# A change to a kernel

A Trainium2 kernel in raw Bass. Each change is traced through the code before it is run; then its result is given, and at the end why.

## The inputs

From the reference program:

~~~python
D_MODEL = 1024
BATCH = 1
SEQ = 2048
DEPTH = 1
CHUNK = 64
N_META = 16
HEAD_DIM = 64
N_Q_HEADS = 16
N_KV_HEADS = 2
Q_PER_KV = N_Q_HEADS // N_KV_HEADS
ATTN_WIDTH = N_Q_HEADS * HEAD_DIM
KV_WIDTH = N_KV_HEADS * HEAD_DIM
WINDOW = 128
WINDOW_CHUNKS = WINDOW // CHUNK
ROT_DIM = HEAD_DIM // 4
ROPE_THETA = 500000.0
POOL_WINDOWS = (2, 4, 8, 16)
N_POOL_GROUPS = len(POOL_WINDOWS)
POOL_WIDTH = D_MODEL
POOL_GROUP_DIM = POOL_WIDTH // N_POOL_GROUPS
MIX_WIDTH = ATTN_WIDTH + POOL_WIDTH
SPLIT_SIZES = (ATTN_WIDTH, KV_WIDTH, KV_WIDTH, ATTN_WIDTH, POOL_WIDTH, POOL_WIDTH)
IN_WIDTH = sum(SPLIT_SIZES)
SPLIT_POINTS = tuple(int(s) for s in np.cumsum(SPLIT_SIZES)[:-1])
EPS = 1e-6
NEG_INF = -1e30
kernel_name = "hymba_swa_sink_pool_hybrid"
_drawn_inputs = setup_inputs
def setup_inputs(seed: int = 0) -> dict:
    key = jax.random.key(seed)
    ks = jax.random.split(key, 9)
    f32 = jnp.float32
    x = jax.random.normal(ks[0], (BATCH, SEQ, D_MODEL), f32)
    meta_tokens = jax.random.normal(ks[1], (N_META, D_MODEL), f32)
    norm_gain = 1.0 + 0.02 * jax.random.normal(ks[2], (DEPTH, D_MODEL), f32)
    w_in = jax.random.normal(ks[3], (DEPTH, D_MODEL, IN_WIDTH), f32) * (D_MODEL ** -0.5)
    attn_sinks = jax.random.normal(ks[4], (DEPTH, N_Q_HEADS), f32)
    w_pool = jax.random.normal(ks[5], (DEPTH, N_POOL_GROUPS, POOL_GROUP_DIM, POOL_GROUP_DIM), f32) * (POOL_GROUP_DIM ** -0.5)
    pool_scale = 1.0 + 0.1 * jax.random.normal(ks[6], (DEPTH, POOL_WIDTH), f32)
    w_out = jax.random.normal(ks[7], (DEPTH, MIX_WIDTH, D_MODEL), f32) * (MIX_WIDTH ** -0.5)
    final_norm_gain = 1.0 + 0.02 * jax.random.normal(ks[8], (D_MODEL,), f32)
    return {"x": x, "meta_tokens": meta_tokens, "norm_gain": norm_gain, "w_in": w_in,
            "attn_sinks": attn_sinks, "w_pool": w_pool, "pool_scale": pool_scale,
            "w_out": w_out, "final_norm_gain": final_norm_gain}
def setup_inputs(seed=0):
    import zlib
    import numpy as np
    out = dict(_drawn_inputs(seed))
    spreads = {}
    factors = {'meta_tokens': 2.77, 'norm_gain': 5.472, 'attn_sinks': 8.0, 'final_norm_gain': 2.996}
    for name, (base, spread) in spreads.items():
        noise = np.random.default_rng([zlib.crc32(name.encode()), seed]).standard_normal(out[name].shape)
        drawn = base * np.exp(spread * noise) if base else spread * noise
        out[name] = jnp.asarray(drawn.astype(out[name].dtype))
    for name, factor in factors.items():
        out[name] = (out[name] * factor).astype(out[name].dtype)
    return out
~~~

## The kernel

This version passes the check below. Parts that the changes do not touch are left out, as marked.

~~~python
from contextlib import ExitStack
import numpy as np
import concourse.bass as bass
from concourse import mybir
F32 = mybir.dt.float32
F32R = mybir.dt.float32r
ACT = mybir.ActivationFunctionType
ALU = mybir.AluOpType
AXX = mybir.AxisListType.X
P = 128
D = 1024
KT = D // P
SEQ = 2048
META = 16
CH = 64
HD = 64
HALVES = 2
TOK = SEQ // HALVES
NTT = TOK // P
NCH = TOK // CH
TB = 512
NTB = TOK // TB
HT = 8
PT = 8
NG = 4
KEYS = META + 2 * CH
# ... lines 27 to 32 stand in the diff
GROUP_BLOCKS = 6
B_BLOCKS = NG * GROUP_BLOCKS
C_STEPS = HT + PT
TG = 2
TPG = NTT // TG
C_BLOCKS = TG * C_STEPS
BLOCKS = A_TILES + B_BLOCKS + C_BLOCKS
USES = A_TILES + B_BLOCKS
FREES = HT + 4 * NG
def build(nc, x, meta, wa, wb, wp, wo, gain_n, gain_f, consts, ident_d, rot, rot_meta, out):
    ctx = ExitStack()
    with ctx:
# ... lines 45 to 49 left out
        def place(name, shape, dt=F32):
            size = 4 * int(np.prod(shape[1:]))
            offset = cursor[0]
            cursor[0] += (size + 31) // 32 * 32
            return at(offset, name, shape, dt), offset
        zh, zh_at = place("zh", [P, NTT, KT, P], F32R)
        zl, zl_at = place("zl", [P, NTT, KT, P], F32R)
        rows_in = [at(offset + 4 * TPG * D, name, [P, TPG, D]) for name, offset in (("rows0", zh_at), ("rows1", zl_at))]
        gates, g_at = place("gates", [P, HT, TOK])
        rows = [rows_in[0], at(g_at, "rows1_out", [P, TPG, D])]
        meta_rows = at(g_at, "meta_rows", [META, D])
# ... lines 61 to 68 stand in the diff
        sin_t = at(pool_at + 4096, "sin_t", [P, TOK])
        gainn = at(pool_at + 8192, "gainn", [P, D])
        swapped = at(pool_at + 12288, "swapped", [P, TOK])
        junk = at(pool_at + 12288, "junk", [P, D])
        r_at = cursor[0]
        pth, pth_at = place("pth", [P, 2, TB], F32R)
        ptl, _ = place("ptl", [P, 2, TB], F32R)
        probs = at(pth_at, "probs", [P, 4, 2 * KEYS])
        ptm, _ = place("ptm", [P, TB], F32R)
        qh, _ = place("qh", [P, HT * CH], F32R)
        ql, _ = place("ql", [P, HT * CH], F32R)
        kmask, _ = place("kmask", [P, 2, CH])
        km, _ = place("km", [P, META])
        kms, _ = place("kms", [P, META])
# ... lines 83 to 88 stand in the diff
        ubuf, u_at = place("ubuf", [P, PRE + TOK])
        rotsrc = at(u_at, "rotsrc", [P, TOK])
        gsh = at(u_at, "gsh", [P, 2, TB], F32R)
        wsum, wsum_at = place("wsum", [P, META + TOK])
        gsl = at(wsum_at, "gsl", [P, 2, TB], F32R)
        vtok, vtok_at = place("vtok", [P, NTT, P])
        gainf = at(vtok_at, "gainf", [P, D])
        kh, _ = place("kh", [P, 2, KPITCH], F32R)
        kl, _ = place("kl", [P, 2, KPITCH], F32R)
        vh, _ = place("vh", [P, 4, HD], F32R)
        vl, _ = place("vl", [P, 4, HD], F32R)
        vmeta, _ = place("vmeta", [P, P], F32R)
        ident, _ = place("ident", [P, P])
        halo, _ = place("halo", [P, PT, META])
        zm, _ = place("zm", [P, KT, 2, META], F32R)
        cst, _ = place("cst", [P, 32])
        rotm, _ = place("rotm", [P, 2, META])
# ... lines 106 to 113 stand in the diff
        ssq, std, rstd = small[:, 0:4], small[:, 4:8], small[:, 8:12]
        epst = small[:, 12:13]
        nsinks = stat[:, 64:72]
        ps = ctx.enter_context(nc.psum_tensor("ps", [P, 8, TB], F32))
        OB, SPARE, PB = 4, 5, (6, 7)
        def sem(name):
            return ctx.enter_context(nc.semaphore(name))
        ident_in = sem("ident_in")
        const_in = sem("const_in")
        meta_in = sem("meta_in")
        gn_first, gn_in = sem("gn_first"), sem("gn_in")
        gf_in = sem("gf_in")
        rot_tab = sem("rot_tab")
        x_first = [sem(f"x_first{i}") for i in range(4)]
        x_in = [sem(f"x_in{i}") for i in range(4)]
        res_in = sem("res_in")
        w_in = [sem(f"w_in{i}") for i in range(2)]
        out_last = sem("out_last")
        out_done = [sem(f"out_done{i}") for i in range(TG)]
        zm_step = sem("zm_step")
        z_ssq, z_std, z_rstd, z_norm, z_t, z_hi, z_lo = (sem("z_" + n) for n in ("ssq", "std", "rstd", "norm", "t", "hi", "lo"))
        w_hi, w_lo, c_used = sem("w_hi"), sem("w_lo"), sem("c_used")
        pb_done = [sem(f"pb_done{i}") for i in range(2)]
        pb_free = [sem(f"pb_free{i}") for i in range(2)]
# ... lines 138 to 144 stand in the diff
        d_sum, d_rcp, p_ready, t_done = sem("d_sum"), sem("d_rcp"), sem("p_ready"), sem("t_done")
        pt_hi, pt_lo = sem("pt_hi"), sem("pt_lo")
        o_done, o_gate = sem("o_done"), sem("o_gate")
        qs_hi, qs_lo, ks_m, ks_hi, qs_ready = sem("qs_hi"), sem("qs_lo"), sem("ks_m"), sem("ks_hi"), sem("qs_ready")
        vw_hi, vw_lo = sem("vw_hi"), sem("vw_lo")
        u_in, u_sum, u_pool, u_hi, u_lo, u_halo = (sem("u_" + n) for n in ("in", "sum", "pool", "hi", "lo", "halo"))
        gs_hi, gs_lo, gs_first = sem("gs_hi"), sem("gs_lo"), sem("gs_first")
        c_done, h_add = sem("c_done"), sem("h_add")
        f_ssq, f_std, f_rstd, f_out = sem("f_ssq"), sem("f_std"), sem("f_rstd"), sem("f_out")
        zero_r = sem("zero_r")
        eps_r = sem("eps_r")
        psc_r = sem("psc_r")
        def block_a(h, a):
            return BLOCKS * h + a
        def block_b(h, g, r):
            return BLOCKS * h + A_TILES + GROUP_BLOCKS * g + r
# ... lines 161 to 189 left out
        def size_b(r):
            return SMALL if r >= 4 else 1024
        block = ctx.enter_context(nc.Block())
        @block.sync
        def _(sp):
# ... lines 195 to 205 left out
            for h in range(HALVES):
# ... lines 207 to 212 left out
                with sp.Fori(0, NG) as g:
                    for r in range(4):
                        load(block_b(h, g, r), r % 2, wb[g, r])
                    for r in range(2):
                        load(block_b(h, g, 4 + r), r, wp[g, r], SMALL)
                for tg in range(TG):
                    with sp.Fori(0, C_STEPS // 2) as i:
                        for slot in range(2):
                            load(block_c(h, tg, 2 * i + slot), slot, wo[2 * i + slot])
            for t in range(TPG):
                sp.wait_ge(f_out, NTT * (HALVES - 1) + TPG + t + 1)
                sp.dma_start(out[HALVES - 1, TPG + t], rows[1][:, t, :]).then_inc(out_last, 16)
            sp.wait_ge(out_last, 16 * TPG)
# ... lines 226 to 236 stand in the diff
            def load_tables(h):
                gp.dma_start(cos_t[:, :], rot[h, 0]).then_inc(rot_tab, 16)
                gp.dma_start(sin_t[:, :], rot[h, 1]).then_inc(rot_tab, 16)
            def store_rows(h, tg):
                with pool.Fori(0, TPG) as t:
                    pool.wait_ge(f_out, NTT * h + TPG * tg + t + 1)
                    gp.dma_start(out[h, TPG * tg + t], rows[tg][:, t, :]).then_inc(out_done[tg], 16)
            for h in range(HALVES):
                for t in range(4, NTT):
                    pool.wait_ge(z_t, NTT * h + t - 4 + 1)
# ... lines 247 to 254 stand in the diff
                def times_cos(r):
                    settle(pool)
                    pool.wait_ge(rot_sw, r + 1)
                    gp.tensor_tensor(rotsrc[:, :], rotsrc[:, :], cos_t[:, :], ALU.mult).then_inc(rot_cos, 1)
                times_cos((1 + HT) * h)
                if h == 0:
                    pool.wait_ge(km_sw, 1)
                    gp.tensor_tensor(km[:, :], km[:, :], rotm[:, 0, :], ALU.mult).then_inc(km_chain, 1)
                    gp.tensor_tensor(kms[:, :], kms[:, :], rotm[:, 1, :], ALU.mult).then_inc(km_chain, 1)
                    pool.wait_ge(km_chain, 2)
                    gp.tensor_tensor(km[:, :], km[:, :], kms[:, :], ALU.add).then_inc(km_chain, 1)
                    pool.wait_ge(km_chain, 3)
                    pool.wait_ge(zero_r, 1)
                    pool.wait_ge(s_done, 1)
                    for kv in range(2):
                        gp.tensor_tensor(kmm[:, kv, :], km[:, :], cst[:, kv:kv + 1].to_broadcast([P, META]), ALU.mult).then_inc(km_chain, 1)
                    pool.wait_ge(km_chain, 5)
                    gp.tensor_copy(kh[:, 0, META0:KPITCH].rearrange("p (k t) -> p k t", t=META), kmm[:, :, :]).then_inc(km_chain, 1)
                    pool.wait_ge(km_chain, 6)
                    gp.tensor_tensor(kl[:, 0, META0:KPITCH].rearrange("p (k t) -> p k t", t=META), kmm[:, :, :],
                                     kh[:, 0, META0:KPITCH].bitcast(F32).rearrange("p (k t) -> p k t", t=META), ALU.subtract).then_inc(km_done, 1)
                    pool.wait_ge(m_ev, 2)
# ... lines 277 to 282 stand in the diff
                gp.memset(ubuf[:, 0:PRE - META], 0.0).then_inc(u_halo, 1)
                with pool.Fori(0, NCH // 2) as pair:
                    for slot in range(2):
                        n = NCH * h + 2 * pair + slot
# ... lines 287 to 290 left out
                        gp.tensor_tensor(kmask[:, :, :], qk[:, c, 0:1, :].to_broadcast([P, 2, CH]),
                                         cst[:, 0:2].unsqueeze(2).to_broadcast([P, 2, CH]), ALU.mult).then_inc(ks_m, 1)
                        gp.tensor_copy(qh[:, :].rearrange("p (j t) -> p j t", t=CH), qk[:, c, 1:1 + HT, :]).then_inc(qs_hi, 1)
                        settle(pool)
                        pool.wait_ge(ks_m, n + 1)
                        gp.tensor_copy(kh[:, :, keys], kmask[:, :, :]).then_inc(ks_hi, 1)
                        settle(pool)
                        pool.wait_ge(qs_hi, n + 1)
                        gp.tensor_tensor(ql[:, :].rearrange("p (j t) -> p j t", t=CH), qk[:, c, 1:1 + HT, :],
                                         qh[:, :].bitcast(F32).rearrange("p (j t) -> p j t", t=CH), ALU.subtract).then_inc(qs_lo, 1)
# ... lines 301 to 326 left out
        def _(act):
            sc = nc.scalar
            def split_hi(h, pos, slot, size=1024):
# ... lines 330 to 336 left out
                sc.activation(wh[:, slot, 0:size], wraw[:, slot, 0:size], ACT.Copy).then_inc(w_hi, 1)
            def square(src, junk, acc):
                return sc.activation(junk, src, ACT.Square, scale=1.0 / 32.0, accum_out=acc)
            def z_head(h, t):
                if h == 0 and t < 4:
                    act.wait_ge(x_first[t], 16)
                else:
                    act.wait_ge(x_in[t % 4], 16 * (2 * h + t // 4))
                square(xr[:, t % 4, :], junk[:, :], ssq[:, t % 4:t % 4 + 1]).then_inc(z_ssq, 1)
                act.wait_ge(z_ssq, NTT * h + t + 1)
                sc.activation(std[:, t % 4:t % 4 + 1], ssq[:, t % 4:t % 4 + 1], ACT.Sqrt, bias=epst).then_inc(z_std, 1)
            def z_tail(h, t):
                act.wait_ge(z_t, NTT * h + t + 1)
                sc.activation(zh[:, t, :, :].rearrange("p k t -> p (k t)"),
                              ps[:, z_bank(t):z_bank(t) + 2, :].rearrange("p b n -> p (b n)"), ACT.Copy).then_inc(z_hi, 1)
            def final_stats(h, t, spill=junk[:, :]):
                k = NTT * h + t
                act.wait_ge(h_add, k + 1)
# ... lines 355 to 360 stand in the diff
                    sc.activation(f_sd[:, 3:4], epst, ACT.Sqrt)
                    z_head(0, 0)
# ... lines 363 to 379 stand in the diff
                def to_rotary(h, a, r):
                    for tb in range(NTB):
                        act.wait_ge(pb_done[tb], use_a(h, a) + 1)
                        if tb == 0:
                            act.wait_ge(rot_done, r)
                        i = sc.activation(rotsrc[:, tb * TB:tb * TB + TB], ps[:, PB[tb], :], ACT.Copy)
                        i.then_inc(rot_in, 1)
                def copy_v(h, tb):
                    act.wait_ge(pb_done[1], use_a(h, 0) + tb + 1)
                    sc.activation(wsum[:, tb * TB:tb * TB + TB], ps[:, PB[1], :], ACT.Copy).then_inc(v_in, 1)
                def copy_k(h, tb):
                    act.wait_ge(pb_done[0], use_a(h, 0) + tb + 1)
                    sc.activation(rotsrc[:, tb * TB:tb * TB + TB], ps[:, PB[0], :], ACT.Copy).then_inc(rot_in, 1)
                z_head(h, 4)
                z_head(h, 5)
                split_hi(h, 1, 1)
# ... lines 396 to 401 stand in the diff
                    z_tail(h, t)
# ... lines 403 to 413 stand in the diff
                        final_stats(h - 1, t, ps[:, 2:4, :].rearrange("p b n -> p (b n)"))
                    act.wait_ge(f_out, NTT * h)
                act.wait_ge(v_t, h + 1)
                sc.activation(vtok[:, :, :].rearrange("p m f -> p (m f)"), ps[:, 0:2, :].rearrange("p b n -> p (b n)"), ACT.Copy).then_inc(v_tok, 1)
                if h == 0:
                    act.wait_ge(vm_t, 1)
                    sc.activation(vmeta[0:32, :], ps[0:32, SPARE, 0:P], ACT.Copy)
                    sc.activation(vmeta[32:64, :], ps[0:32, SPARE, 0:P], ACT.Copy).then_inc(vm_hi, 1)
                def tanh(use, tb):
                    act.wait_ge(pb_done[tb], use + 1)
                    sc.activation(wsum[:, tb * TB:tb * TB + TB], ps[:, PB[tb], :], ACT.Tanh, scale=0.5).then_inc(tanh_r, 1)
# ... lines 425 to 430 left out
                with act.Fori(0, NG) as g:
                    for sub in range(4):
# ... lines 433 to 441 left out
                        sc.activation(esink, sarg, ACT.Exp).then_inc(s_exp, 1)
                        if sub in (1, 2):
                            ut = PT * h + 2 * g + sub - 1
                            act.wait_ge(u_pool, ut + 1)
                            sc.activation(plh[:, sub - 1, :], wsum[:, META:META + TOK], ACT.Copy).then_inc(u_hi, 1)
                        def copy_out(tb):
                            if sub < 2:
                                act.wait_ge(pb_done[tb], use_b(h, g, sub) + 1)
                                if tb == 0:
                                    act.wait_ge(u_halo, (1 + PT) * h + 1 + 2 * g + sub + h)
                                sc.activation(ubuf[:, PRE + tb * TB:PRE + tb * TB + TB], ps[:, PB[tb], :], ACT.Copy).then_inc(u_in, 1)
                            else:
                                if sub == 2 and tb == 0:
# ... lines 455 to 460 stand in the diff
                        sc.activation(vh[lo_p:hi_p, 0:4:3, :], vtok[lo_p:hi_p, 2 * g + sub // 2, :].rearrange("p (k d) -> p k d", k=2),
                                      ACT.Copy).then_inc(vw_hi, 1)
                        act.wait_ge(t_done, n + 1)
                        for kv in range(2):
                            sc.activation(pth[:, kv, :], ps[:, kv, :], ACT.Copy).then_inc(pt_hi, 1)
                        sc.activation(ptm[0:32, :], ps[0:32, 2, :], ACT.Copy).then_inc(pt_hi, 1)
                        sc.activation(ptm[64:96, :], ps[0:32, 2, :], ACT.Copy).then_inc(pt_hi, 1)
# ... lines 468 to 470 left out
                def gated_hi(tg, e, slot):
                    slot_free_c(act, h, tg, e)
                    sc.activation(gsh[:, slot, :], gates[:, e, tg * TB:tg * TB + TB], ACT.Copy).then_inc(gs_hi, 1)
                act.wait_ge(o_gate, NCH * h + NCH // TG + CREDIT)
                sc.activation(gsh[:, 0, :], gates[:, 0, 0:TB], ACT.Copy).then_inc(gs_hi, 1)
# ... lines 476 to 478 left out
                for tg in range(TG):
                    last_group = h + 1 == HALVES and tg + 1 == TG
# ... lines 481 to 502 left out
        def _(dve):
            ve = nc.vector
            def split_lo(b, slot, size=1024):
                dve.wait_ge(w_hi, b + 1)
                ve.tensor_tensor(wl[:, slot, 0:size], wraw[:, slot, 0:size], wh[:, slot, 0:size].bitcast(F32), ALU.subtract).then_inc(w_lo, 1)
# ... lines 508 to 512 left out
            def z_head(h, t):
                i = t % 4
                dve.wait_ge(z_std, NTT * h + t + 1)
                ve.reciprocal(rstd[:, i:i + 1], std[:, i:i + 1]).then_inc(z_rstd, 1)
                dve.wait_ge(z_rstd, NTT * h + t + 1)
                ve.scalar_tensor_tensor(xr[:, i, :], xr[:, i, :], rstd[:, i:i + 1], gainn[:, :], ALU.mult, ALU.mult).then_inc(z_norm, 1)
            def z_tail(h, t):
                dve.wait_ge(z_hi, NTT * h + t + 1)
                ve.tensor_tensor(zl[:, t, :, :].rearrange("p k t -> p (k t)"),
                                 ps[:, z_bank(t):z_bank(t) + 2, :].rearrange("p b n -> p (b n)"),
                                 zh[:, t, :, :].rearrange("p k t -> p (k t)").bitcast(F32), ALU.subtract).then_inc(z_lo, 1)
            def final_rows(h, t):
                k = NTT * h + t
                i = t % 4
                dve.wait_ge(f_std, k + 1)
                ve.reciprocal(f_rs[:, i:i + 1], f_sd[:, i:i + 1]).then_inc(f_rstd, 1)
                dve.wait_ge(f_rstd, k + 1)
                row = rows[t // TPG][:, t % TPG, :]
                ve.scalar_tensor_tensor(row, row, f_rs[:, i:i + 1], gainf[:, :], ALU.mult, ALU.mult).then_inc(f_out, 1)
            dve.wait_ge(gn_first, 16)
            z_head(0, 0)
# ... lines 534 to 541 stand in the diff
            dve.wait_ge(zm_step, 2)
            ve.reciprocal(f_rs[0:META, 0:1], f_sd[0:META, 0:1]).then_inc(zm_step, 1)
            dve.wait_ge(zm_step, 3)
            ve.scalar_tensor_tensor(meta_rows[:, :], meta_rows[:, :], f_rs[0:META, 0:1], gainn[0:META, :], ALU.mult, ALU.mult).then_inc(zm_step, 1)
            dve.wait_ge(const_in, 32)
# ... lines 547 to 554 stand in the diff
                        z_tail(h, t)
                SWAP = [(i + 8) % 16 if i < 16 else i for i in range(32)]
                def swap(r):
                    dve.wait_ge(rot_in, 2 * r + 2)
                    hold()
# ... lines 560 to 562 left out
                def rotate(r, dst):
                    dve.wait_ge(rot_sin, r + 1)
                    dve.wait_ge(rot_cos, r + 1)
                    hold()
                    ve.tensor_tensor(dst, rotsrc[:, :].rearrange("p (c t) -> p c t", t=CH),
# ... lines 568 to 574 stand in the diff
                z_head(h, 4)
                z_head(h, 5)
# ... lines 577 to 596 stand in the diff
                else:
                    dve.wait_ge(out_done[1], 16 * TPG * h)
                with dve.Fori(0, HT) as j:
                    split_lo(block_a(h, 3 + 2 * j), 1)
                    swap((1 + HT) * h + 1 + j)
                    split_lo(block_a(h, 4 + 2 * j), 0)
                    rotate((1 + HT) * h + 1 + j, qk[:, :, 1 + j, :])
                    for tb in range(NTB):
                        silu(gates[:, j, tb * TB:tb * TB + TB], use_a(h, 3 + 2 * j), (2 * HT + 2 * PT) * h + 2 * j + tb + 1, tb)
                with dve.Fori(0, NG) as g:
                    for sub in range(4):
# ... lines 608 to 616 left out
                        ve.tensor_reduce(mx, scores, AXX, ALU.max).then_inc(s_max, 1)
# ... lines 618 to 620 left out
                        ve.tensor_tensor(sarg, negm, sinks, ALU.add).then_inc(s_sarg, 1)
                        if sub in (1, 2):
                            ut = PT * h + 2 * g + sub - 1
                            dve.wait_ge(u_in, 2 * ut + 2)
                            if h == 0:
                                dve.wait_ge(m_ev, 2 + ut + 1)
                            hold()
                            ve.tensor_tensor_scan(wsum[:, :], ubuf[:, META:PRE + TOK], ubuf[:, bass.ds(META - (2 << g), META + TOK)], 0.0,
                                                  ALU.add, ALU.subtract).then_inc(u_sum, 1)
                            dve.wait_ge(u_sum, ut + 1)
                            ve.scalar_tensor_tensor(wsum[:, META:META + TOK], wsum[:, META:META + TOK], cst[:, bass.ds(2 + g, 1)],
                                                    ubuf[:, PRE:PRE + TOK], ALU.mult, ALU.subtract).then_inc(u_pool, 1)
                            if h == 0:
                                ve.tensor_copy(halo[:, 2 * g + sub - 1, :], ubuf[:, TOK + PRE - META:TOK + PRE]).then_inc(u_halo, 1)
# ... lines 635 to 641 stand in the diff
                        ve.reciprocal(rden, dsum).then_inc(d_rcp, 1)
# ... lines 643 to 648 stand in the diff
                        def gate_tile(tb):
                            if sub >= 2:
# ... lines 651 to 663 stand in the diff
                        dve.wait_ge(pt_hi, 4 * n + 4)
                        ve.tensor_tensor(ptm[32:64, :], ps[0:32, 2, :], ptm[0:32, :].bitcast(F32), ALU.subtract).then_inc(pt_lo, 1)
                        gate_tile(1)
                        dve.wait_ge(o_done, n + 1 + CREDIT)
                        gslice = gates[:, 0:HT, bass.ds((4 * g + sub) * CH, CH)]
                        ve.scalar_tensor_tensor(gslice, ps[:, OB, :].rearrange("p (j t) -> p j t", t=CH), 0.5, gslice, ALU.mult, ALU.mult).then_inc(o_gate, 1)
                    split_lo(block_b(h, g, 5), 1, SMALL)
                    for dt in range(2):
                        if dt == 1:
                            split_lo(block_b(h, g, 6), 0)
                        for tb in range(NTB):
                            dve.wait_ge(pb_done[tb], use_b(h, g, 4 + dt) + 1)
                            gt = gates[:, HT + 2 * g + dt, tb * TB:tb * TB + TB]
                            ve.scalar_tensor_tensor(gt, ps[:, PB[tb], :], stat[:, bass.ds(56 + 2 * g + dt, 1)], gt, ALU.mult, ALU.mult).then_inc(pb_free[tb], 1)
                def gated_lo(tg, e, slot):
                    b = C_BLOCKS * h + C_STEPS * tg + e
                    dve.wait_ge(gs_hi, b + 1)
                    ve.tensor_tensor(gsl[:, slot, :], gates[:, e, tg * TB:tg * TB + TB], gsh[:, slot, :].bitcast(F32), ALU.subtract).then_inc(gs_lo, 1)
# ... lines 682 to 684 left out
                for tg in range(TG):
                    last_group = h + 1 == HALVES and tg + 1 == TG
# ... lines 687 to 700 left out
                    with dve.Fori(peeled // 2, C_STEPS // 2 - 1) as i:
# ... lines 702 to 704 left out
                    if not last_group:
                        split_lo(block_c(h, tg, C_STEPS - 1) + 1, 0)
                    if tg + 1 < TG:
                        gated_lo(tg + 1, 0, 0)
# ... lines 709 to 717 stand in the diff
            def rhs_z(z, tb, k):
                return z[:, tb * (TB // P):(tb + 1) * (TB // P), k, :]
            def project_hi_first(slot, z_lo_count):
                for k in range(KT):
                    w_h, w_l = wh[:, slot, k * P:k * P + P], wl[:, slot, k * P:k * P + P]
                    te.matmul(ps[:, PB[0], :], w_h, rhs_z(zh, 0, k), start=k == 0, stop=False)
                    te.matmul(ps[:, PB[0], :], w_l, rhs_z(zh, 0, k), start=False, stop=False)
                pe.wait_ge(z_lo, z_lo_count)
                for k in range(KT):
                    last = te.matmul(ps[:, PB[0], :], wh[:, slot, k * P:k * P + P], rhs_z(zl, 0, k), start=False, stop=k == KT - 1)
                last.then_inc(pb_done[0], 1)
            def project(slot, tb, k0, k1, bank=None):
                bank = tb if bank is None else bank
                for k in range(k0, k1):
                    w_h, w_l = wh[:, slot, k * P:k * P + P], wl[:, slot, k * P:k * P + P]
                    te.matmul(ps[:, PB[bank], :], w_h, rhs_z(zh, tb, k), start=k == 0, stop=False)
                    te.matmul(ps[:, PB[bank], :], w_h, rhs_z(zl, tb, k), start=False, stop=False)
                    last = te.matmul(ps[:, PB[bank], :], w_l, rhs_z(zh, tb, k), start=False, stop=k == KT - 1)
                if k1 == KT:
                    last.then_inc(pb_done[bank], 1)
# ... lines 738 to 748 stand in the diff
                    pe.wait_ge(z_lo, NTT * h + t - 2)
                elif h > 0:
                    pe.wait_ge(h_add, NTT * h - TPG + t + 1)
# ... lines 752 to 767 stand in the diff
                    for tb in range(NTB):
                        bank_free(tb)
                        project(slot, tb, 0, KT)
# ... lines 771 to 776 stand in the diff
                if h == 0:
                    pe.wait_ge(zm_step, 7)
                project(1, 0, 0, 4, bank=1)
                z_transpose(h, 7)
                project(1, 0, 4, KT, bank=1)
                pe.wait_ge(z_lo, NTT * (h + 1))
                pe.wait_ge(rot_in, 2 * (1 + HT) * h + 1)
                project(0, 1, 0, KT, bank=0)
# ... lines 785 to 797 stand in the diff
                last.then_inc(v_t, 1)
                if h == 0:
                    pe.wait_ge(vmm_r, 1)
                    te.transpose(ps[0:32, SPARE, 0:P], vmm[:, :], ident[:, :]).then_inc(vm_t, 1)
                project(0, 1, 0, KT)
                def gate_tile(j):
                    tile_a(3 + 2 * j, 1, lambda tb: pe.wait_ge(rot_in, 2 * ((1 + HT) * h + 1 + j) + tb + 1))
# ... lines 805 to 811 left out
                with pe.Fori(0, NG) as g:
                    for sub in range(4):
# ... lines 814 to 816 left out
                        for u in range(4):
# ... lines 818 to 822 left out
                            last = te.matmul(so, q_l, k_h, start=False, stop=True)
# ... lines 824 to 826 left out
                        def bank_free(tb):
                            if sub in (1, 2):
                                pe.wait_ge(u_in, 2 * (ut - 1) + tb + 1)
                            else:
                                pe.wait_ge(pb_free[tb], FREES * h + HT + 4 * g + sub // 3 + CREDIT)
                        bank_free(0)
                        project(slot, 0, 0, KT)
                        if h == 0 and sub < 2:
                            pe.wait_ge(m_ev, 2 + 2 * g + sub)
                            project_meta(slot)
                        bank_free(1)
                        project(slot, 1, 0, 3)
                        pe.wait_ge(p_ready, n + 1)
                        for kv in range(2):
                            for u in range(4):
                                te.transpose(ps[:, kv, u * P:u * P + P], probs[:, u, kv * KPITCH:kv * KPITCH + 2 * CH], ident[:, :])
# ... lines 843 to 848 stand in the diff
                        pe.wait_ge(o_gate, n + CREDIT)
                        ob = ps[:, OB, :]
                        for kv in range(2):
                            v_h = vh[:, 2 * kv:2 * kv + 2, :].rearrange("p a d -> p (a d)")
                            v_l = vl[:, 2 * kv:2 * kv + 2, :].rearrange("p a d -> p (a d)")
                            te.matmul(ob, v_h, pth[:, kv, :], start=kv == 0, stop=False)
                            te.matmul(ob, v_h, ptl[:, kv, :], start=False, stop=False)
                            te.matmul(ob, v_l, pth[:, kv, :], start=False, stop=False)
                        te.matmul(ob, vmeta[0:96, :], ptm[0:96, :], start=False, stop=True).then_inc(o_done, 1)
                    for dt in range(2):
                        pe.wait_ge(w_lo, block_b(h, g, 4 + dt) + 1)
                        pe.wait_ge(u_lo, PT * h + 2 * g + 2)
                        for tb in range(NTB):
                            pe.wait_ge(pb_free[tb], FREES * h + HT + 4 * g + 2 + dt + CREDIT)
                            mo = ps[:, PB[tb], :]
                            for ct in range(2):
# ... lines 865 to 867 left out
                                last = te.matmul(mo, m_l, plh[:, ct, tb * TB:tb * TB + TB], start=False, stop=ct == 1)
                            last.then_inc(pb_done[tb], 1)
                for tg in range(TG):
                    def step(e, slot, first=False, final=False):
# ... lines 872 to 876 left out
                        for t in range(TPG):
# ... lines 878 to 885 left out
                            for dh in range(2):
                                w_h, w_l = wh[:, slot, dh * TB:dh * TB + TB], wl[:, slot, dh * TB:dh * TB + TB]
# ... lines 888 to 890 left out
                                last = te.matmul(co, g_l, w_h, start=False, stop=final)
# ... lines 892 to 968 left out
~~~

## The check

Each version is built for the chip and then run in the instruction-level simulator with its race detector on. The run must end, and the outputs must be finite and agree with the reference within bounds. A version can fail by a data race, a semaphore race, a deadlock, NaN or inf, wrong values, a read of memory that it has not written, or a refusal by the build. The simulator fills memory that was never written with NaN and refuses most reads of bytes that still belong to an earlier tile.

## Change 1, to the kernel above

~~~diff
--- before.py
+++ after.py
@@ -27,6 +27,7 @@
 KPITCH = KEYS + META
 META0 = 2 * CH
 EPS = 1e-6
+WARM = 20
 SCALE = HD ** -0.5
 PRE = 32
 A_TILES = 2 + 2 * HT
@@ -61,8 +62,7 @@
         qk, qk_at = place("qk", [P, NCH, 1 + HT, CH])
         gates = at(g_at, "gates_all", [P, HT + PT, TOK])
         wraw, _ = place("wraw", [P, 2, 1024])
-        wh, _ = place("wh", [P, 2, 1024], F32R)
-        wl, _ = place("wl", [P, 2, 1024], F32R)
+        wsplit, _ = place("wsplit", [P, 2, 2, 1024], F32R)
         plh, pool_at = place("plh", [P, 2, TOK], F32R)
         pll, _ = place("pll", [P, 2, TOK], F32R)
         cos_t = at(pool_at, "cos_t", [P, TOK])
@@ -83,6 +83,7 @@
         kmm, _ = place("kmm", [P, 2, META])
         vm, _ = place("vm", [P, META])
         vmm, _ = place("vmm", [P, 2 * META])
+        mprod, _ = place("mprod", [P, 2 * P])
         assert cursor[0] <= r_at + 4 * 4096
         xr = at(r_at, "xr", [P, 4, D])
         cursor[0] = r_at + 4 * 4096
@@ -106,8 +107,8 @@
         stat, _ = place("stat", [P, 72])
         small, _ = place("small", [P, 16])
         assert cursor[0] <= 229344, cursor[0]
-        kvmask, invw, negfirst = cst[:, 0:2], cst[:, 2:6], cst[:, 6:10]
         sinks, pscale = cst[:, 10:18], cst[:, 18:26]
+        wh, wl = wsplit[:, :, 0, :], wsplit[:, :, 1, :]
         mx, negm, sarg, esink = (stat[:, 8 * i:8 * i + 8] for i in range(4))
         den, dsum, rden, pgate = (stat[:, 8 * i:8 * i + 8] for i in range(4, 8))
         f_ss, f_sd, f_rs = (stat[:, 8 * i:8 * i + 4] for i in range(3))
@@ -138,7 +139,7 @@
         rot_in, rot_sw, rot_sin, rot_cos, rot_done = (sem("rot_" + n) for n in ("in", "sw", "sin", "cos", "done"))
         v_in, v_t, v_tok = sem("v_in"), sem("v_t"), sem("v_tok")
         vmm_r, vm_t, vm_hi, vm_done = sem("vmm_r"), sem("vm_t"), sem("vm_hi"), sem("vm_done")
-        m_done, m_ev = sem("m_done"), sem("m_ev")
+        m_prod, m_sb, m_done, m_ev = sem("m_prod"), sem("m_sb"), sem("m_done"), sem("m_ev")
         km_sw, km_chain, km_done = sem("km_sw"), sem("km_chain"), sem("km_done")
         tanh_r = sem("tanh_r")
         s_done, s_mask, s_max, s_negm, s_sarg, s_exp = (sem("s_" + n) for n in ("done", "mask", "max", "negm", "sarg", "exp"))
@@ -226,11 +227,11 @@
         @block.gpsimd
         def _(pool):
             gp = nc.gpsimd
+            gp.memset(kh[:, :, :].bitcast(F32), 0.0).then_inc(zero_r, 1)
             gp.dma_start(ident[:, :], ident_d).then_inc(ident_in, 16)
             gp.dma_start(cst[:, :], consts).then_inc(const_in, 16)
             gp.dma_start(rotm[:, :, :], rot_meta).then_inc(const_in, 16)
             gp.dma_start(meta_rows[:, :], meta).then_inc(meta_in, 16)
-            gp.memset(kh[:, :, :].bitcast(F32), 0.0).then_inc(zero_r, 1)
             gp.memset(kl[:, :, :].bitcast(F32), 0.0).then_inc(s_done, CREDIT)
             gp.memset(vh[:, :, :].bitcast(F32), 0.0).then_inc(o_gate, CREDIT)
             gp.memset(vl[:, :, :].bitcast(F32), 0.0).then_inc(o_done, CREDIT)
@@ -247,8 +248,6 @@
                     gp.dma_start(xr[:, t - 4, :], x[h, t]).then_inc(x_in[t - 4], 16)
                 if h == 0:
                     load_tables(0)
-                else:
-                    store_rows(h - 1, TG - 1)
                 pool.wait_ge(rot_tab, 32 * (h + 1))
                 if h == 0:
                     pool.wait_ge(const_in, 32)
@@ -277,6 +276,8 @@
                     for kv in range(2):
                         last = gp.tensor_tensor(vmm[:, META * kv:META * kv + META], vm[:, :], cst[:, kv:kv + 1].to_broadcast([P, META]), ALU.mult)
                     last.then_inc(vmm_r, 1)
+                if h > 0:
+                    store_rows(h - 1, TG - 1)
                 with pool.Fori(0, HT) as j:
                     times_cos((1 + HT) * h + 1 + j)
                 pool.wait_ge(rot_done, (1 + HT) * (h + 1))
@@ -355,6 +356,9 @@
                 square(rows[t // TPG][:, t % TPG, :], spill, f_ss[:, t % 4:t % 4 + 1]).then_inc(f_ssq, 1)
                 act.wait_ge(f_ssq, k + 1)
                 sc.activation(f_sd[:, t % 4:t % 4 + 1], f_ss[:, t % 4:t % 4 + 1], ACT.Sqrt, bias=epst).then_inc(f_std, 1)
+            def copy_meta(count):
+                act.wait_ge(m_prod, count + 1)
+                sc.activation(mprod[0:2 * META, :], ps[0:2 * META, SPARE, 0:2 * P], ACT.Copy).then_inc(m_sb, 1)
             for h in range(HALVES):
                 if h == 0:
                     act.wait_ge(eps_r, 1)
@@ -363,17 +367,15 @@
                     z_head(0, 1)
                     z_tail(0, 0)
                     z_head(0, 2)
+                    z_head(0, 3)
                     z_tail(0, 1)
-                    z_head(0, 3)
+                    z_tail(0, 2)
                     split_hi(0, 0, 0)
-                    z_tail(0, 2)
                     z_tail(0, 3)
                     act.wait_ge(meta_in, 16)
                     square(meta_rows[:, :], junk[0:META, :], f_ss[0:META, 0:1]).then_inc(zm_step, 1)
                     act.wait_ge(zm_step, 1)
                     sc.activation(f_sd[0:META, 0:1], f_ss[0:META, 0:1], ACT.Sqrt, bias=epst[0:META]).then_inc(zm_step, 1)
-                    act.wait_ge(zm_step, 5)
-                    sc.activation(zm[:, :, 0, :], ps[:, PB[1], 0:KT * META].rearrange("p (k t) -> p k t", t=META), ACT.Copy).then_inc(zm_step, 1)
                 else:
                     for t in range(4):
                         z_tail(h, t)
@@ -396,6 +398,9 @@
                 z_head(h, 6)
                 z_head(h, 7)
                 copy_k(h, 0)
+                if h == 0:
+                    act.wait_ge(zm_step, 5)
+                    sc.activation(zm[:, :, 0, :], ps[:, PB[1], 0:KT * META].rearrange("p (k t) -> p k t", t=META), ACT.Copy).then_inc(zm_step, 1)
                 if h > 0:
                     act.wait_ge(out_done[0], 16 * TPG * h)
                 for t in range(4, NTT):
@@ -403,11 +408,11 @@
                 copy_v(h, 0)
                 copy_k(h, 1)
                 if h == 0:
-                    act.wait_ge(m_done, 1)
+                    copy_meta(0)
                 split_hi(h, 2, 0)
                 copy_v(h, 1)
                 if h == 0:
-                    act.wait_ge(m_done, 2)
+                    copy_meta(1)
                 else:
                     act.wait_ge(z_lo, NTT * (h + 1))
                     for t in range(TPG, NTT):
@@ -455,6 +460,8 @@
                                     act.wait_ge(u_lo, PT * h + 2 * g + 2)
                                 tanh(use_b(h, g, sub), tb)
                         copy_out(0)
+                        if h == 0 and sub < 2:
+                            copy_meta(2 + 2 * g + sub)
                         slot = sub % 2
                         lo_p, hi_p = slot * CH, slot * CH + CH
                         act.wait_ge(o_done, n + CREDIT)
@@ -534,8 +541,8 @@
             z_head(0, 1)
             z_tail(0, 0)
             z_head(0, 2)
+            z_head(0, 3)
             z_tail(0, 1)
-            z_head(0, 3)
             split_lo(0, 0)
             z_tail(0, 2)
             z_tail(0, 3)
@@ -547,8 +554,6 @@
             ve.tensor_scalar(pgate, pscale, 0.5, None, ALU.mult).then_inc(psc_r, 1)
             ve.tensor_scalar(nsinks, sinks, -1.0, None, ALU.mult).then_inc(psc_r, 1)
             dve.wait_ge(psc_r, 2)
-            dve.wait_ge(zm_step, 6)
-            ve.tensor_tensor(zm[:, :, 1, :], ps[:, PB[1], 0:KT * META].rearrange("p (k t) -> p k t", t=META), zm[:, :, 0, :].bitcast(F32), ALU.subtract).then_inc(zm_step, 1)
             for h in range(HALVES):
                 if h > 0:
                     for t in range(4):
@@ -568,7 +573,7 @@
                                      swapped[:, :].rearrange("p (c t) -> p c t", t=CH), ALU.add).then_inc(rot_done, 1)
                 def meta_sum(dst, count):
                     dve.wait_ge(m_done, count + 1)
-                    ve.tensor_reduce(dst, ps[:, SPARE, 0:2 * META].rearrange("p (l t) -> p t l", l=2), AXX, ALU.add).then_inc(m_ev, 1)
+                    ve.tensor_reduce(dst, ps[:, SPARE, 2 * P:2 * P + 2 * META].rearrange("p (l t) -> p t l", l=2), AXX, ALU.add).then_inc(m_ev, 1)
                 def silu(dst, use, count, tb):
                     dve.wait_ge(tanh_r, count)
                     ve.scalar_tensor_tensor(dst, wsum[:, tb * TB:tb * TB + TB], 1.0, ps[:, PB[tb], :], ALU.add, ALU.mult).then_inc(pb_free[tb], 1)
@@ -577,20 +582,24 @@
                 split_lo(block_a(h, 1), 1)
                 z_head(h, 6)
                 z_head(h, 7)
+                if h == 0:
+                    dve.wait_ge(zm_step, 6)
+                    ve.tensor_tensor(zm[:, :, 1, :], ps[:, PB[1], 0:KT * META].rearrange("p (k t) -> p k t", t=META), zm[:, :, 0, :].bitcast(F32), ALU.subtract).then_inc(zm_step, 1)
                 for t in range(4, NTT):
                     z_tail(h, t)
-                if h == 0:
-                    meta_sum(km[:, :], 0)
                 split_lo(block_a(h, 2), 0)
                 dve.wait_ge(rot_tab, 32 * (h + 1))
                 swap((1 + HT) * h)
                 if h == 0:
+                    meta_sum(km[:, :], 0)
+                    dve.wait_ge(m_ev, 1)
                     ve.stream_shuffle(kms[:, :], km[:, :], SWAP).then_inc(km_sw, 1)
+                rotate((1 + HT) * h, qk[:, :, 0, :])
+                if h == 0:
                     meta_sum(vm[:, :], 1)
                 else:
                     for t in range(TPG, NTT):
                         final_rows(h - 1, t)
-                rotate((1 + HT) * h, qk[:, :, 0, :])
                 if h == 0:
                     dve.wait_ge(vm_hi, 1)
                     ve.tensor_tensor(vmeta[64:96, :], ps[0:32, SPARE, 0:P], vmeta[0:32, :].bitcast(F32), ALU.subtract).then_inc(vm_done, 1)
@@ -635,7 +644,6 @@
                         if h > 0 and sub < 2:
                             dve.wait_ge(u_halo, 1 + PT + 1 + 2 * g + sub)
                             ve.tensor_copy(ubuf[:, PRE - META:PRE], halo[:, 2 * g + sub, :]).then_inc(u_halo, 1)
-                        split_lo(block_b(h, g, sub + 1), (sub + 1) % 2, size_b(sub + 1))
                         dve.wait_ge(s_exp, n + 1)
                         ve.tensor_tensor(dsum, den, esink, ALU.add).then_inc(d_sum, 1)
                         dve.wait_ge(d_sum, n + 1)
@@ -643,6 +651,7 @@
                         dve.wait_ge(d_rcp, n + 1)
                         pr = probs[:, :, :].rearrange("p u (k s) -> p (u k) s", k=2)
                         ve.tensor_tensor(pr, pr, rden.unsqueeze(2).to_broadcast([P, 8, KEYS]), ALU.mult).then_inc(p_ready, 1)
+                        split_lo(block_b(h, g, sub + 1), (sub + 1) % 2, size_b(sub + 1))
                         if sub in (1, 2):
                             dve.wait_ge(u_hi, ut + 1)
                             ve.tensor_tensor(pll[:, sub - 1, :], wsum[:, META:META + TOK], plh[:, sub - 1, :].bitcast(F32), ALU.subtract).then_inc(u_lo, 1)
@@ -651,13 +660,13 @@
                                 silu(gates[:, HT + 2 * g + sub - 2, tb * TB:tb * TB + TB], None,
                                      (2 * HT + 2 * PT) * h + 2 * HT + 2 * (2 * g + sub - 2) + tb + 1, tb)
                         gate_tile(0)
-                        if h == 0 and sub < 2:
-                            meta_sum(ubuf[:, PRE - META:PRE], 2 + 2 * g + sub)
                         slot = sub % 2
                         lo_p, hi_p = slot * CH, slot * CH + CH
                         dve.wait_ge(vw_hi, n + 1)
                         ve.tensor_tensor(vl[lo_p:hi_p, 0:4:3, :], vtok[lo_p:hi_p, 2 * g + sub // 2, :].rearrange("p (k d) -> p k d", k=2),
                                          vh[lo_p:hi_p, 0:4:3, :].bitcast(F32), ALU.subtract).then_inc(vw_lo, 1)
+                        if h == 0 and sub < 2:
+                            meta_sum(ubuf[:, PRE - META:PRE], 2 + 2 * g + sub)
                         for kv in range(2):
                             dve.wait_ge(pt_hi, 4 * n + kv + 1)
                             ve.tensor_tensor(ptl[:, kv, :], ps[:, kv, :], pth[:, kv, :].bitcast(F32), ALU.subtract)
@@ -709,9 +718,8 @@
                     dve.wait_ge(res_in, 16 * (NTT * h + TPG * (tg + 1)))
                     for t in range(TPG):
                         add_rows(tg, t)
-                        if last_group and t > 0:
-                            final_rows(h, TPG + t - 1)
-            final_rows(HALVES - 1, NTT - 1)
+            for t in range(TPG, NTT):
+                final_rows(HALVES - 1, t)
         @block.tensor
         def _(pe):
             te = nc.tensor
@@ -738,11 +746,15 @@
                 return last
             def project_meta(slot):
                 for k in range(KT):
-                    w_h, w_l = wh[:, slot, k * P:k * P + P], wl[:, slot, k * P:k * P + P]
-                    te.matmul(ps[:, SPARE, 0:2 * META], w_h, zm[:, k, :, :].rearrange("p l t -> p (l t)"), start=k == 0, stop=False)
-                    last = te.matmul(ps[:, SPARE, 0:META], w_l, zm[:, k, 0, :], start=False, stop=k == KT - 1)
+                    last = te.matmul(ps[0:2 * META, SPARE, 0:2 * P], zm[:, k, :, :].rearrange("p l t -> p (l t)"),
+                                     wsplit[:, slot, :, k * P:k * P + P], start=k == 0, stop=k == KT - 1)
+                last.then_inc(m_prod, 1)
+            def turn_meta(count):
+                pe.wait_ge(m_sb, count + 1)
+                for l in range(2):
+                    last = te.matmul(ps[:, SPARE, 2 * P:2 * P + 2 * META], mprod[0:2 * META, l * P:l * P + P],
+                                     ident[0:2 * META, 0:2 * META], start=l == 0, stop=l == 1)
                 last.then_inc(m_done, 1)
-                return last
             def z_transpose(h, t):
                 pe.wait_ge(z_norm, NTT * h + t + 1)
                 if t >= 3:
@@ -752,16 +764,14 @@
                 for k in range(KT):
                     last = te.transpose(ps[:, z_bank(t) + k // 4, (k % 4) * P:(k % 4) * P + P], xr[:, t % 4, k * P:k * P + P], ident[:, :])
                 last.then_inc(z_t, 1)
+            pe.wait_ge(zero_r, 1)
+            with pe.Fori(0, WARM):
+                te.matmul(ps[:, SPARE, 0:2 * KEYS], kh[:, 0, 0:P], kh[:, :, :].rearrange("p k s -> p (k s)")[:, 0:2 * KEYS], start=True, stop=True)
             pe.wait_ge(ident_in, 16)
             for h in range(HALVES):
                 for t in range(4):
                     z_transpose(h, t)
-                if h == 0:
-                    pe.wait_ge(zm_step, 4)
-                    for k in range(KT):
-                        last = te.transpose(ps[:, PB[1], k * META:k * META + META], meta_rows[:, k * P:k * P + P], ident[0:META, 0:META])
-                    last.then_inc(zm_step, 1)
-                else:
+                if h > 0:
                     pe.wait_ge(h_add, NTT * h)
                 def tile_a(a, slot, bank_free):
                     pe.wait_ge(w_lo, block_a(h, a) + 1)
@@ -771,6 +781,11 @@
                 pe.wait_ge(w_lo, block_a(h, 0) + 1)
                 pe.wait_ge(z_hi, NTT * h + 4)
                 project_hi_first(0, NTT * h + 4)
+                if h == 0:
+                    pe.wait_ge(zm_step, 4)
+                    for k in range(KT):
+                        last = te.transpose(ps[:, PB[1], k * META:k * META + META], meta_rows[:, k * P:k * P + P], ident[0:META, 0:META])
+                    last.then_inc(zm_step, 1)
                 for t in range(4, 7):
                     z_transpose(h, t)
                 pe.wait_ge(w_lo, block_a(h, 1) + 1)
@@ -785,13 +800,19 @@
                 if h == 0:
                     project_meta(0)
                 pe.wait_ge(v_in, 2 * h + 1)
-                project(1, 1, 0, KT, bank=1)
+                project(1, 1, 0, 4, bank=1)
+                if h == 0:
+                    turn_meta(0)
+                project(1, 1, 4, KT, bank=1)
                 if h == 0:
                     pe.wait_ge(m_ev, 1)
                     project_meta(1)
                 pe.wait_ge(w_lo, block_a(h, 2) + 1)
                 pe.wait_ge(rot_in, 2 * (1 + HT) * h + 2)
-                project(0, 0, 0, KT)
+                project(0, 0, 0, 4)
+                if h == 0:
+                    turn_meta(1)
+                project(0, 0, 4, KT)
                 pe.wait_ge(v_in, 2 * (h + 1))
                 for m in range(NTT):
                     last = te.transpose(ps[:, m // 4, (m % 4) * P:(m % 4) * P + P], wsum[:, m * P:m * P + P], ident[:, :])
@@ -843,6 +864,8 @@
                         for u in range(4):
                             last = te.transpose(ps[0:32, 2, u * P:u * P + P], probs[:, u, META0:KPITCH], ident[:, :])
                         last.then_inc(t_done, 1)
+                        if h == 0 and sub < 2:
+                            turn_meta(2 + 2 * g + sub)
                         project(slot, 1, 3, KT)
                         pe.wait_ge(pt_lo, n + 1)
                         pe.wait_ge(vw_lo, n + 1)
~~~

### Trace

1. Hunks in order.
 - `WARM = 20`.
 - `wh`/`wl` become views of `wsplit [P,2,2,1024]`.
 - `mprod [P,256]` is placed in the region under `xr`.
 - Three `cst` names go; semaphores `m_prod` and `m_sb` arrive.
 - The `kh` memset moves first on the pool queue.
 - `store_rows` moves behind the first `times_cos`.
 - ACT gains `copy_meta`; its start-up order and the `zm` copy move.
 - DVE: `z_head(0,3)`, the `zm` subtract, `meta_sum` (columns 256:288), `rotate`, `split_lo` and the final rows move.
 - PE: `project_meta` writes `ps[0:32, SPARE, 0:256]`; `turn_meta` and a warm-up loop are new; the meta transposes move.

2. Space. From `r_at`: pth 4096, ptl 8192, ptm 10240, qh 12288, ql 14336, kmask 14848, km 14912, kms 14976, kmm 15104, vm 15168, vmm 15296, mprod 16320. The assert allows 16384, so it holds by 64 bytes. The cursor is then reset to `r_at + 4 * 4096`, and `wsplit` equals the old pair in size, so the total is unchanged.

3. Does `mprod` clash with `xr[:, 3, :]` (bytes 12288 to 16384)? Its first write is `copy_meta(0)`, after ACT ran `z_tail(0,7)`, which waits `z_t` 8, so the transpose reading slot 3 has finished. Later tiles of half 0 do not use the slot. The next x loads also cover `pth`, `qh` and `ql`, used until the last chunk, whereas `mprod` ends at group 3, sub 1. The loads' exact guard is in omitted lines; it already has to cover those later buffers.

4. Warm-up. `kh` is [P,2,160], 320 columns, and 0:288 is read, all covered by the memset with `zero_r`; PE waits `zero_r` 1. The output is 288 fp32, within a 512-column bank. The next pool write into `kh` follows `km_sw`, which follows `m_done` 1, raised by a later PE matmul. The Trainium skill's TensorE page states that matmuls complete in program order, so these reads have ended. SPARE is next written by PE itself.

5. Arithmetic of the new meta product. `zm[:, k]` as stationary is [128,32]; the moving operand is `[128,2,128]`. Row 16l+t holds z part l, columns 0:128 hold the wh product and 128:256 the wl product. `turn_meta` computes `mprod[0:32, l*128+c].T @ ident[0:32,0:32]`, adding the hi and lo column halves into 32 columns. `meta_sum` then adds the two z parts. The result is the old sum plus zl·wl, a tiny term nearer the exact product. `start` is at k=0 and l=0, each group complete before the next opens in bank 5. The columns 0:256 that the second `start` unmarks were already copied.

6. Who orders bank 5? Count 0: PE raises `m_prod` 1, ACT copies and raises `m_sb` 1, PE turns and raises `m_done` 1, DVE reduces and raises `m_ev` 1, and PE waits `m_ev` 1 before `project_meta(1)`. Count 1 ends at `m_ev` 2; the `vmm` transpose waits `vmm_r`, which the pool raises after `m_ev` 2. In group 0 sub 0 the wait is `m_ev` 2, sub 1 waits 3, group 1 sub 0 waits 4, and group 3 sub 1 waits 9. Each equals the previous count's reduction. For the `vmeta` readers before count 2, the DVE subtraction precedes the gate tiles whose `pb_free` PE consumes. No engine pair overlaps.

7. `mprod` reuse: `copy_meta(c+1)` waits `m_prod` c+2, raised after `turn_meta(c)` on PE in order. Closed. Weight slots: `split_hi(h,2,0)` formerly followed `m_done` 1; now `copy_meta(0)` waits `m_prod` 1, the last read of slot 0 by `project_meta(0)`. Slot 1 is the same through `m_prod` 2. In part B, project of block 1 on the same slot follows `project_meta`, so its completion covers the read.

8. Start-up cycle? DVE `split_lo(0,0)` waits `w_hi` 1; ACT reaches it after `z_tail(0,2)`, which needs `z_t` 3 and so `z_norm` 3, already produced. PE transpose 3 needs `z_lo` 1, from `z_tail(0,0)`. ACT `z_tail(0,3)` needs `z_norm` 4, which DVE raises before `z_tail(0,1)`. No cycle.

9. `zm`: PE runs `project_hi_first`, waits `zm_step` 4, transposes into bank 7 and raises 5. It then transposes tiles 4 to 6, needing `z_norm` up to 7 and of `z_lo` only 4. ACT does `copy_k(0,0)`, copies `zm`, 6; DVE subtracts, 7; PE waits 7 before using bank 7. Tile 7's transpose needs `z_lo` 5, which DVE makes after 7. Closed. `meta_rows` lies in gates, first overwritten by `silu` much later.

10. K and V chain, half 0. ACT order: `copy_v(0)`, `copy_k(1)`, `copy_meta(0)`, `split_hi 2`, `copy_v(1)`, `copy_meta(1)`. PE: V projection k 0 to 3, turn 0, the rest, `m_ev` 1. DVE `split_lo 2` and `swap(0)` need `w_hi` 3 and `rot_in` 2, both supplied without `m_ev`. The shuffle of `km` now has `m_ev` 1. `rotate(0)` needs `rot_cos` 1, which the pool raises before `km_sw`. Then turn 1 feeds `m_done` 2. It terminates.

11. Part B, sub 0. PE raises `m_prod` 3 before waiting `p_ready`; ACT's `copy_out(0)` needs `u_halo` 1 (memset). For sub 1 it needs 2, from the halo copy before `p_ready`. DVE reaches `meta_sum` after `vw_hi`, which ACT raises before `t_done`. The scan at ut=0 needs `m_ev` 3, raised in sub 0. In sub 1 the scan of the old `ubuf` precedes the new meta write on DVE, with `u_sum` waited. The moved `split_lo` supplies only the next sub's weights, and this sub's PE wait is already met.

12. Half 1: the pool does `times_cos(9)` before `store_rows`; DVE does `rotate(9)` and then the four final rows. ACT runs stats, then waits `f_out` 8 before `vtok` overwrites `gainf`. DVE waits `out_done[1]` only after the final rows. `rotate` writes `qk` at 32 KiB past `g_at`, outside `rows1_out`'s 16 KiB. No cycle, no overlap.

13. The ending: four `add_rows`, then four `final_rows`, distinct `f_rs` columns; `h_add` does not depend on the `f_out` of these four `final_rows`. The removed names `kvmask`, `invw`, `negfirst` have no printed user.

14. No fault is found. The riskiest access is `copy_meta` reusing bank 5 and `mprod`; `act.wait_ge(m_prod, count + 1)`, `pe.wait_ge(m_sb, count + 1)` and the `m_ev` waits close it. The remaining doubt is in omitted lines. The forecast is a pass.

Verdict before the run: it passes the check (chance of passing: 83 in 100).

### Result

The version passed the check.

## Why change 1 passed

A near version failed with a data race:

~~~text
RaceCondition: Single-core race (core 0)
READ(km_74) without proper synchronization with prior op WRITE(km_74) which is DVE instruction #39, but this READ is only synchronized with DVE instructions through #37.
Prior Instruction I-1798 : DVE TensorReduce wait:S[m_done]>=1 out=[dt.float32@km_74_set:[[16, 128], [1, 16]]] in=[dt.float32@ps_set+2816:[[4096, 128], [1, 16], [16, 2]]] op=AluOpType.add axis=AxisListType.X  update:S[m_ev]++1
[cut]
~~~

From that version to this one:

~~~diff
--- before.py
+++ after.py
@@ -249,6 +249,4 @@
                 if h == 0:
                     load_tables(0)
-                else:
-                    store_rows(h - 1, TG - 1)
                 pool.wait_ge(rot_tab, 32 * (h + 1))
                 if h == 0:
@@ -279,4 +277,6 @@
                         last = gp.tensor_tensor(vmm[:, META * kv:META * kv + META], vm[:, :], cst[:, kv:kv + 1].to_broadcast([P, META]), ALU.mult)
                     last.then_inc(vmm_r, 1)
+                if h > 0:
+                    store_rows(h - 1, TG - 1)
                 with pool.Fori(0, HT) as j:
                     times_cos((1 + HT) * h + 1 + j)
@@ -593,4 +593,5 @@
                 if h == 0:
                     meta_sum(km[:, :], 0)
+                    dve.wait_ge(m_ev, 1)
                     ve.stream_shuffle(kms[:, :], km[:, :], SWAP).then_inc(km_sw, 1)
                 rotate((1 + HT) * h, qk[:, :, 0, :])
~~~

The easiest place to break was the DVE read of `km`. The change moves `meta_sum(km[:, :], 0)` from before `split_lo(block_a(h, 2), 0)` and `swap((1 + HT) * h)` to directly before `ve.stream_shuffle(kms[:, :], km[:, :], SWAP)`. The reduce writes `km` and the very next DVE instruction reads it. `dve.wait_ge(m_ev, 1)` holds the shuffle until the reduce's own increment has fired.

The near version lacks only that wait in this place. Its message names the writer, the `TensorReduce` I-1798 (DVE #39), which increments `m_ev`, and says that the read of `km_74` is synchronized only through #37. The cut text does not name the reader; likely it is the shuffle.

The rule is in the message and in the Trainium skill's VectorE page: issue order and the DRAIN do not make a same-engine read after write safe, and a semaphore does.

In the earlier passing kernel the split and the swap stood between writer and reader. The printed waits there, on `w_hi`, `rot_tab` and `rot_in`, do not follow `m_ev`. The protection was likely in the left-out lines of `swap`; the print does not settle it.

On a chip. No chip run of this version is shown, and a pass in the simulator leaves that open.

The trace in hindsight. The forecast was right. Step 10 decided it: "The shuffle of `km` now has `m_ev` 1". It is brief and does not say that the split and the swap no longer stand between writer and reader, but it names the line that closes the risk.

The result settles, for the simulator, the doubt of step 14 about "omitted lines", including the guard on the next x loads that step 3 left open. The 64 spare bytes of step 2 recount correctly: 16384 minus 16320.

To carry over. When a reorder puts a DVE reader directly behind the DVE instruction that writes its operand, check for a wait or an explicit drain between them that covers the writer; a wait that covered it in the old order may now stand before the writer.
